# A change to a kernel

A Trainium2 kernel in raw Bass. Each change is traced through the code before it is run; then its result is given, and at the end why.

## The inputs

From the reference program:

~~~python
D_MODEL = 1024
BATCH = 1
SEQ = 512
DEPTH = 1
CHUNK = 64
N_META = 16
LEAD_PAD = 112
QBLOCK = 128
MIX_WIDTH = D_MODEL
RET_HEADS = 4
RET_DIM = MIX_WIDTH // 2 // RET_HEADS
DSA_HEADS = 8
DSA_OUT_DIM = MIX_WIDTH // 2 // DSA_HEADS
DSA_KV_DIM = 128
DSA_QK_DIM = DSA_KV_DIM
IDX_HEADS = 8
IDX_DIM = 64
DSA_TOPK_MAX = 256
ROPE_THETA = 10000.0
PEER_HEADS = 8
PEER_NKEYS = 128
PEER_N_EXPERTS = PEER_NKEYS * PEER_NKEYS
PEER_KEY_DIM = 256
PEER_TOPK = 16
PEER_BLOCK = 128
EPS = 1e-6
NEG = -1e30
SPLIT_SIZES = (RET_HEADS * RET_DIM,) * 4 + (DSA_HEADS * DSA_QK_DIM, DSA_KV_DIM, DSA_KV_DIM,
                                            IDX_HEADS * IDX_DIM, IDX_DIM, IDX_HEADS)
IN_WIDTH = sum(SPLIT_SIZES)
kernel_name = "hybrid_retention_dsa_peer_meta"
_drawn_inputs = setup_inputs
def setup_inputs(seed: int = 0) -> dict:
    key = jax.random.key(seed)
    ks = jax.random.split(key, 12)
    f32 = jnp.float32
    x = jax.random.normal(ks[0], (BATCH, SEQ, D_MODEL), f32)
    meta_tokens = jax.random.normal(ks[1], (N_META, D_MODEL), f32)
    norm_mix = 1.0 + 0.02 * jax.random.normal(ks[2], (DEPTH, D_MODEL), f32)
    w_in = jax.random.normal(ks[3], (DEPTH, D_MODEL, IN_WIDTH), f32) * D_MODEL ** -0.5
    w_uv = jax.random.normal(ks[4], (DEPTH, DSA_HEADS, DSA_KV_DIM, DSA_OUT_DIM), f32) * DSA_KV_DIM ** -0.5
    w_out = jax.random.normal(ks[5], (DEPTH, MIX_WIDTH, D_MODEL), f32) * MIX_WIDTH ** -0.5
    norm_ffn = 1.0 + 0.02 * jax.random.normal(ks[6], (DEPTH, D_MODEL), f32)
    peer_wq = jax.random.normal(ks[7], (DEPTH, D_MODEL, PEER_HEADS, PEER_KEY_DIM), f32) * D_MODEL ** -0.5
    peer_subkeys = jax.random.normal(ks[8], (DEPTH, PEER_HEADS, 2, PEER_NKEYS, PEER_KEY_DIM // 2), f32) * (PEER_KEY_DIM // 2) ** -0.5
    peer_u = jax.random.normal(ks[9], (DEPTH, PEER_N_EXPERTS, D_MODEL), f32) * D_MODEL ** -0.5
    peer_v = jax.random.normal(ks[10], (DEPTH, PEER_N_EXPERTS, D_MODEL), f32) * PEER_HEADS ** -0.5
    norm_final = 1.0 + 0.02 * jax.random.normal(ks[11], (D_MODEL,), f32)
    return {"x": x, "meta_tokens": meta_tokens, "norm_mix": norm_mix, "w_in": w_in,
            "w_uv": w_uv, "w_out": w_out, "norm_ffn": norm_ffn, "peer_wq": peer_wq,
            "peer_subkeys": peer_subkeys, "peer_u": peer_u, "peer_v": peer_v,
            "norm_final": norm_final}
def setup_inputs(seed=0):
    import zlib
    import numpy as np
    out = dict(_drawn_inputs(seed))
    spreads = {}
    factors = {}
    for name, (base, spread) in spreads.items():
        noise = np.random.default_rng([zlib.crc32(name.encode()), seed]).standard_normal(out[name].shape)
        drawn = base * np.exp(spread * noise) if base else spread * noise
        out[name] = __import__('jax').numpy.asarray(drawn.astype(out[name].dtype))
    for name, factor in factors.items():
        out[name] = (out[name] * factor).astype(out[name].dtype)
    return out
~~~

## The kernel

This version passes the check below. Parts that the changes do not touch are left out, as marked.

~~~python
from contextlib import ExitStack
import numpy as np
import concourse.bass as bass
from concourse import mybir
P = 128
D = 1024
KT = D // P
META = 16
FRAMES = 512
NB = FRAMES // P
ROWS = META + FRAMES
CHUNK = 64
RET_HEADS, RET_DIM = 4, 128
DSA_HEADS, DSA_DIM, DSA_OUT = 8, 128, 64
# ... lines 15 to 28 left out
AX = mybir.AxisListType
# ... lines 30 to 54 left out
def tables():
    f = np.float32
    pos = np.concatenate([np.arange(META, ROWS), np.arange(META)]).astype(f)
    out = {}
    for name, d in (("rope128", RET_DIM), ("rope64", IDX_DIM)):
# ... lines 60 to 65 left out
        t[:META, NB] = full[FRAMES:]
# ... lines 67 to 72 left out
    decay_meta = np.zeros((META, RET_HEADS, FRAMES), f)
    for h in range(RET_HEADS):
        decay[:, h] = np.where(seen, gamma[h] ** np.abs(n - m), 0.0) * RET_DIM ** -0.5
        decay_meta[:, h] = gamma[h] ** (n + META - np.arange(META)[:, None]) * RET_DIM ** -0.5
    out["decay"] = decay
    out["decay_meta"] = decay_meta
    out["ident"] = np.eye(P, dtype=f)
    out["iota"] = np.tile(np.arange(P, dtype=f), (P, 1))
    return out
def program(nc, io):
    with ExitStack() as ctx:
        in_phase, lasting = [], []
        def sem(name):
            in_phase.append(nc.alloc_semaphore(name))
            return in_phase[-1]
# ... lines 88 to 94 left out
        def sb(name, shape, dt=F32, c=None, side=None):
            return (c or ctx).enter_context(nc.sbuf_tensor(name, shape, dt, side=side))
        def sb_high(name, shape, dt=F32, c=None):
            return sb(name, shape, dt, c, "right")
        ident = sb("ident", [P, P])
        iota = sb("iota", [P, P])
        psum = ctx.enter_context(nc.psum_tensor("psum", [P, 8, 512], F32))
# ... lines 102 to 105 left out
        base = dict(nc=nc, io=io, sem=sem, sb=sb, psum=psum, ident=ident, iota=iota, gates_d=gates_d, acts_d=acts_d, acts_s=acts_s)
        with ExitStack() as rows_ctx:
# ... lines 108 to 111 left out
            stream = ExitStack()
# ... lines 113 to 117 left out
            st = dict(
                dq_t=sb("dq_t", [P, DSA_HEADS, FRAMES], c=stream),
                dk_t=sb("dk_t", [P, ROWS], c=stream),
                dv=sb("dv", [P, NB + 1, DSA_DIM], c=stream),
                bias=sb("sel_bias", [P, NB, ROWS], c=stream),
                gate=sb("gate", [P, NB, 512], c=stream),
            )
            st.update(rq_t=ret["rq_t"], rk_t=ret["rk_t"], rv=ret["rv"])
            with ExitStack() as c2:
# ... lines 127 to 129 left out
                with ExitStack() as c3:
                    normed_inputs(c3, hi, lo, mixed, st, ws, **base)
                with ExitStack() as c3:
                    project(c3, hi, lo, st, mixed, ws, **base)
            free_semaphores()
            ret["decay"] = sb_high("decay", [P, RET_HEADS, FRAMES], c=high)
            ret["decay_m"] = sb_high("decay_m", [META, RET_HEADS, FRAMES], c=high)
            ret["ret_scores"] = sb_high("ret_scores", [P, 2, NB + 1, FRAMES], c=high)
            heads = NB * DSA_HEADS
            ab = dict(
                sums=sb("ret_sums", [P, RET_HEADS, FRAMES], c=stream),
                stats=sb("ret_stats", [P, RET_HEADS, NB, 6], c=stream),
                moments=sb("ret_moments", [P, RET_HEADS, NB, 2], c=stream),
                rstd=sb("ret_rstd", [P, RET_HEADS, NB], c=stream),
                var=sb("ret_var", [P, RET_HEADS, NB], c=stream),
# ... lines 145 to 151 stand in the diff
                peak=sb("att_peak", [P, heads], c=stream),
                shift=sb("att_shift", [P, heads], c=stream),
                total=sb("att_total", [P, heads], c=stream),
                inv=sb("att_inv", [P, heads], c=stream),
                g_row=sb("g_ffn_row", [P, D], c=stream),
                mean=sb("ffn_mean", [P, NB], c=stream),
                rstd_f=sb("ffn_rstd", [P, NB], c=stream),
                step=sb("ffn_step", [P, NB], c=stream),
            )
            ss = sb("ss_ffn", [P, NB, 2], c=stream)
# ... lines 162 to 165 left out
            ws_out = WeightStream(stream, "out", sem, sb)
            stream.close()
            h2 = mixed
            with ExitStack() as c:
# ... lines 170 to 175 left out
                with ExitStack() as c3:
                    wq = TileStream(c3, "wq", lasting_sem, sb, psum, (0, 1), WQ_RING, WQ_RING)
                    mix_rows(ab, st, ret, mixed, x_hi, x_lo, ws_out, ss, wq, ut, g_row_d=g_row_d, **base)
# ... lines 179 to 187 left out
def normed_inputs(c, hi, lo, mixed, st, ws, **base):
    nc, io, sem, sb, psum = (base[x] for x in ("nc", "io", "sem", "sb", "psum"))
    ident, iota = base["ident"], base["iota"]
    spare = st["gate"][0:META].rearrange("p b n -> p (b n)")
    xm, xmn = spare[:, 0:D], spare[:, D:2 * D]
    pads = (st["rv"][:, 0], st["dv"][:, 0])
    xn = sb("xn_mix", [P, NB, D], c=c)
    gcol = sb("gcol_mix", [P, KT], c=c)
    mt = sb("mt_mix", [P, KT, META], c=c)
# ... lines 197 to 210 left out
    meta_turned = sem("meta_turned")
# ... lines 212 to 218 left out
    with nc.Block() as block:
        @block.sync
        def _(sp):
            sp.dma_start(ident[:], io["ident"]).then_inc(ident_in, 16)
# ... lines 223 to 240 left out
        def _(dve):
            def roots(g):
                cols = GROUPS[g]
                dve.wait_ge(squared, cols.stop)
                nc.vector.tensor_scalar(ss[:, cols], ss[:, cols], 1.0 / D, EPS, ALU.mult, ALU.add).then_inc(mean_done, 1)
                dve.wait_ge(root, g + 1)
                refine_rstd(nc, dve, refined, g, rstd[:, cols], ss[:, cols], step[:, cols])
            def scale_rows(b):
                nc.vector.tensor_scalar(xn[:, b], mixed[:, b], rstd[:, b + 1:b + 2], None, ALU.mult).then_inc(scaled, 1)
            nc.vector.memset(ss[:], 1.0).then_inc(ss_init, 1)
            roots(0)
            nc.vector.tensor_scalar(xmn, xm, rstd[0:META, 0:1], None, ALU.mult).then_inc(scaled, 1)
# ... lines 253 to 255 left out
            dve.wait_ge(meta_turned, 1)
            nc.vector.tensor_tensor(mt[:], psum[:, META_BANK, 0:KT * META].rearrange("p (k m) -> p k m", m=META),
                                    gcol[:].unsqueeze(2).broadcast_to([P, KT, META]), ALU.mult).then_inc(mt_done, 1)
            dve.wait_ge(mt_done, 1)
            nc.vector.tensor_copy(hi[:, :, 0:META], mt[:]).then_inc(mt_done, 1)
            dve.wait_ge(mt_done, 2)
            nc.vector.tensor_tensor(lo[:, :, 0:META], mt[:], hi[:, :, 0:META].bitcast(F32), ALU.subtract).then_inc(mt_done, 1)
# ... lines 263 to 265 left out
            for k in range(KT):
                dve.wait_ge(hi_done, k + 1)
                nc.vector.scalar_tensor_tensor(
                    out=lo[:, k, META:ROWS], in0=psum[:, k, :], scalar=gcol[:, k:k + 1],
                    in1=hi[:, k, META:ROWS].bitcast(F32), op0=ALU.mult, op1=ALU.subtract).then_inc(lo_done, 1)
        @block.scalar
        def _(act):
# ... lines 273 to 280 left out
            load_root_table(nc, sb, c, "mix", ident)
            act.wait_ge(ss_init, 1)
            act.wait_ge(meta_in, 16)
            nc.scalar.activation(xmn, xm, ACT.Square, accum_out=ss[0:META, 0:1]).then_inc(squared, 1)
# ... lines 285 to 293 left out
            for k in range(KT):
                act.wait_ge(turned, k + 1)
                nc.scalar.activation(hi[:, k, META:ROWS], psum[:, k, :], ACT.Copy,
                                     scale=gcol[:, k:k + 1]).then_inc(hi_done, 1)
        @block.tensor
        def _(pe):
            def turn(b, k):
                return nc.tensor.transpose(psum[:, k, b * P:(b + 1) * P], xn[:, b, k * P:(k + 1) * P], ident[:])
            def keep_busy(bank, n):
                for _ in range(n):
                    nc.tensor.transpose(psum[:, bank, 0:P], ident[:], ident[:])
# ... lines 305 to 311 left out
            last.then_inc(meta_turned, 1)
# ... lines 313 to 336 left out
    def __init__(self, c, name, sem, sb, ring=WRING):
# ... lines 338 to 345 left out
def load_unit(sp, ws, u, pieces):
    if u >= RAWRING:
        sp.wait_ge(ws.lo_done, u - RAWRING + 1)
    at = 0
    for src in pieces:
        w = src.shape[1]
        sp.dma_start(ws.raw[:, u % RAWRING, at:at + w], src).then_inc(ws.loaded[u % RAWRING], 16)
        at += w
def split_hi(nc, act, ws, u, loads, w):
# ... lines 355 to 357 left out
    nc.scalar.activation(ws.hi[:, u % ws.ring, 0:w], ws.raw[:, u % RAWRING, 0:w], ACT.Copy).then_inc(ws.hi_done, 1)
# ... lines 359 to 380 left out
def project(c, hi, lo, st, mixed, ws, nc, io, sem, sb, psum, ident, **_):
# ... lines 382 to 428 left out
    rounds_at, done, at = [[] for _ in outs], 0, first_round
# ... lines 430 to 449 left out
    with nc.Block() as block:
        @block.sync
        def _(sp):
            sp.dma_start(rope128[:], io["rope128"]).then_inc(tables_in, 16)
            sp.dma_start(rope64[:], io["rope64"]).then_inc(tables_in, 16)
            for u in range(KT, len(units)):
                load_unit(sp, ws, u, in_unit(io, u))
                if u == len(units) // 2:
                    sp.dma_start(mixed[:, NB - 1, 0:FRAMES], io["decay"][:, 0]).then_inc(first_decay_in, 16)
                    sp.dma_start(mixed[0:META, NB - 1, FRAMES:2 * FRAMES], io["decay_meta"][:, 0]).then_inc(first_decay_in, 16)
# ... lines 460 to 512 left out
        def dve_rotate(dve, i):
# ... lines 514 to 519 left out
            for src, heads, w, table, dst in rope_parts(name, b):
# ... lines 521 to 524 left out
                if heads == 1:
                    cos = table[0:r, b, 0].unsqueeze(1).broadcast_to([r, 2, half])
                    nc.vector.tensor_tensor(tc[:, 0], x[:, 0], cos, ALU.mult)
                    nc.vector.tensor_tensor(tss[:, 0, 0], x[:, 0, 1], table[0:r, b, 1], ALU.mult)
                    last = nc.vector.tensor_tensor(tss[:, 0, 1], x[:, 0, 0], table[0:r, b, 2], ALU.mult)
                else:
                    cos = table[0:r, b, 0].unsqueeze(1).unsqueeze(1).broadcast_to([r, heads, 2, half])
                    nc.vector.tensor_tensor(tc, x, cos, ALU.mult)
                    for t in range(2):
                        sin = table[0:r, b, 1 + t].unsqueeze(1).broadcast_to([r, heads, half])
                        last = nc.vector.tensor_tensor(tss[:, :, t], x[:, :, 1 - t], sin, ALU.mult)
            last.then_inc(cos_done, 1)
        def dve_add(dve, j):
# ... lines 538 to 543 left out
            if h == 0:
                nc.vector.tensor_scalar(r, relu[:, j % 4, 0:w], iw[:, b, 0:1], None, ALU.mult).then_inc(idx_added, 1)
            else:
                dve.wait_ge(idx_added, j - pieces(b)[0] + 1)
                nc.vector.scalar_tensor_tensor(out=r, in0=relu[:, j % 4, 0:w], scalar=iw[:, b, h:h + 1],
                                               in1=r, op0=ALU.mult, op1=ALU.add).then_inc(idx_added, 1)
        def dve_round(dve, q, t):
# ... lines 551 to 563 left out
            if t == ROUNDS - 1:
                nc.vector.tensor_scalar(r, r, TAKEN, NEG, ALU.not_equal, ALU.mult).then_inc(bias_done, 1)
# ... lines 566 to 584 left out
        def _(pool):
            u = KT
            pool.wait_ge(ws.lo_done, KT)
            for i, (ci, name, b) in enumerate(outs):
# ... lines 589 to 599 left out
                if name == "misc":
                    nc.gpsimd.tensor_tensor(rot[0:r, n % 2, 0:192], t_cos[0:r, n % 2, 0:192], t_sin[0:r, n % 2, 0:192], ALU.add)
                    nc.gpsimd.tensor_tensor(rot[0:r, n % 2, 192:256], t_cos[0:r, n % 2, 128:192],
                                            t_sin[0:r, n % 2, 128:192], ALU.add).then_inc(rot_done, 1)
                else:
                    nc.gpsimd.tensor_tensor(rot[0:r, n % 2, :], t_cos[0:r, n % 2, :], t_sin[0:r, n % 2, :],
                                            ALU.add).then_inc(rot_done, 1)
        @block.scalar
        def _(act):
            def copy_turned(i):
# ... lines 610 to 614 left out
                col = META + b * P if b < NB else 0
                if name == "misc":
                    nc.scalar.activation(st["dk_t"][:, col:col + r], bank[:, 0:r], ACT.Copy)
                    nc.scalar.activation(ik_t[:, col:col + r], bank[:, P:P + r], ACT.Copy).then_inc(turned_copied, 1)
                    return
                v = bank.rearrange("p (h n) -> p h n", n=P)[:, :, 0:r]
                if name == "rk":
                    dst = st["rk_t"][:, :, col:col + r]
                else:
                    tile, h0 = {"iq": (iq_t, 0), "dq0": (st["dq_t"], 0), "dq1": (st["dq_t"], 4), "rq": (st["rq_t"], 0)}[name]
                    dst = tile[:, h0:h0 + 4, b * P:(b + 1) * P]
                nc.scalar.activation(dst, v, ACT.Copy).then_inc(turned_copied, 1)
            def copy_plain(i):
# ... lines 628 to 631 left out
                if name == "rg":
                    nc.scalar.activation(st["gate"][:, b], bank, ACT.Silu).then_inc(copied, 1)
                elif name == "rv":
                    nc.scalar.activation(st["rv"][0:r, slot], bank[0:r], ACT.Copy).then_inc(copied, 1)
                else:
                    act.wait_ge(cos_done, nrot[i] + 1)
                    if b < NB:
                        nc.scalar.activation(iw[:, b], bank[:, 256 + IDX_DIM:MISC_W], ACT.Copy,
                                             scale=float(IDX_HEADS ** -0.5 * IDX_DIM ** -0.5))
                    nc.scalar.activation(st["dv"][0:r, slot], bank[0:r, P:2 * P], ACT.Copy).then_inc(copied, 1)
# ... lines 642 to 664 left out
def refine_rstd(nc, dve, refined, n, rstd, var, step):
    at = 5 * n
    nc.vector.reciprocal(rstd, rstd).then_inc(refined, 1)
    dve.wait_ge(refined, at + 1)
    nc.vector.tensor_tensor(step, rstd, rstd, ALU.mult).then_inc(refined, 1)
    dve.wait_ge(refined, at + 2)
    nc.vector.tensor_tensor(step, step, var, ALU.mult).then_inc(refined, 1)
    dve.wait_ge(refined, at + 3)
    nc.vector.tensor_scalar(step, step, -0.5, 1.5, ALU.mult, ALU.add).then_inc(refined, 1)
    dve.wait_ge(refined, at + 4)
    nc.vector.tensor_tensor(rstd, rstd, step, ALU.mult).then_inc(refined, 1)
    dve.wait_ge(refined, at + 5)
def mix_rows(ab, st, ret, mixed, x_hi, x_lo, ws, ss, wq, ut, nc, io, sem, sb, psum, ident, g_row_d, **_):
    decay, decay_m, ret_scores = ret["decay"], ret["decay_m"], ret["ret_scores"]
    rq_t, rk_t, rv = ret["rq_t"], ret["rk_t"], ret["rv"]
# ... lines 680 to 685 stand in the diff
    tables_in = [sem(f"decay_in{h}") for h in range(RET_HEADS)]
    meta_in = sem("decay_meta_in")
    uv_in = sem("uv_in")
    g_turned = sem("g_row_turned")
    g_in = sem("g_row_in")
    padded = sem("meta_padded")
# ... lines 692 to 700 left out
    normed = sem("ret_normed")
    gated = sem("ret_gated")
    att_scored = sem("att_scored")
    mask_done = sem("att_mask_done")
    shift_done = sem("att_shift_done")
# ... lines 706 to 711 stand in the diff
    inv_done = sem("att_inv_done")
    att_done = sem("att_done")
    m_turned = sem("m_turned")
    m_hi_done = sem("m_hi_done")
    m_lo_done = sem("m_lo_done")
# ... lines 717 to 729 left out
    UNITS = NB * DSA_HEADS
    STEPS = UNITS + 4
    scale = float(DSA_DIM ** -0.5)
    HALF = KT // 2
    T_BANK, NORM_BANKS = 5, (2, 4, 6, 7, 5)
# ... lines 735 to 738 left out
    LATE_ROOT = DSA_HEADS
# ... lines 740 to 742 left out
    def keys(j):
        return slice(0, META) if j == 0 else slice(META + (j - 1) * P, META + j * P)
    def sums_bank(h):
        return h if h < LAST_HEAD else LAST_SUMS
    def block_of(i):
        return ORDER[i // DSA_HEADS]
# ... lines 749 to 756 left out
    def filler(i):
        if i == UNITS + 1:
            return LAST, 0
        p, s = divmod(i - (DSA_HEADS + 3), DSA_HEADS)
        return (p, s) if 0 <= p < LAST else (None, None)
    with nc.Block() as block:
        @block.sync
        def _(sp):
            def load_w(u):
                half, k = divmod(SLOT_OF.index(u), KT)
# ... lines 767 to 774 left out
            sp.dma_start(w_uv[:], io["w_uv"]).then_inc(uv_in, 16)
            with nc.allow_non_contiguous_dma("one row of gains"):
                sp.dma_start(g_row_d.rearrange("o (k p) -> p (o k)", p=P), io["norm_ffn"]).then_inc(g_turned, 16)
            for u in range(RAWRING):
                load_w(u)
            sp.wait_ge(g_turned, 16)
            sp.dma_start(g_row[:], g_row_d[0:1, :].broadcast_to([P, D])).then_inc(g_in, 16)
            for u in range(RAWRING, 2 * KT):
# ... lines 783 to 789 stand in the diff
            for t in range(2, 4):
                wq.load(sp, io["peer_wq"], t)
            sp.wait_ge(projected, 2 * NB)
            for t in range(2):
# ... lines 794 to 801 stand in the diff
                for j in range(NB + 1):
                    i = h * (NB + 1) + j
                    if i >= 4:
                        pe.wait_ge(decayed, i - 3)
                    m, q0 = (META if j == 0 else P), queries(j)
                    nc.tensor.matmul(psum[0:m, 4 + i % 4, 0:FRAMES - q0], rk_t[:, h, keys(j)],
                                     rq_t[:, h, q0:FRAMES], start=True, stop=True).then_inc(scored, 1)
            def weigh(h, blocks):
                pe.wait_ge(decayed, (h + 1) * (NB + 1))
                for b in blocks:
                    for j in range(b + 2):
                        at = b * P - queries(j)
                        last = nc.tensor.matmul(psum[:, sums_bank(h), b * P:(b + 1) * P], ret_scores[:, h % 2, j, at:at + P],
# ... lines 815 to 818 left out
            def scores(i):
                b, h = block_of(i), i % DSA_HEADS
# ... lines 821 to 825 left out
                for x in range(n):
                    last = nc.tensor.matmul(psum[:, 2 * (i % 2) + x, 0:w], st["dq_t"][:, h, b * P:(b + 1) * P],
                                            st["dk_t"][:, x * w:(x + 1) * w], start=True, stop=True)
                last.then_inc(att_scored, 1)
            def turn_probs(i):
                b = block_of(i)
# ... lines 832 to 839 stand in the diff
                last.then_inc(probs_turned, 1)
            def values(i):
                b = block_of(i)
# ... lines 843 to 852 stand in the diff
                if h == 0 and p:
                    pe.wait_ge(att_done, p)
# ... lines 855 to 861 stand in the diff
                    pe.wait_ge(m_lo_done, n)
                if r:
# ... lines 864 to 869 stand in the diff
                last.then_inc(m_turned, 1)
            def project_half(p, half, r):
                if r == 0 and p:
                    pe.wait_ge(added, 2 * (p - 1) + half + 1)
                pe.wait_ge(m_lo_done, 2 * p + r + 1)
# ... lines 875 to 882 left out
            def turn_normed(p):
                pe.wait_ge(scaled, p + 1)
                for r in range(2):
# ... lines 886 to 888 left out
                    for x in range(HALF):
                        k = r * HALF + x
                        last = nc.tensor.transpose(psum[:, NORM_BANKS[n % 5], x * P:(x + 1) * P],
                                                   xn[p][:, k * P:(k + 1) * P], ident[:])
# ... lines 893 to 910 left out
                if h + 1 == LAST_HEAD:
                    scores(0)
                if h < LAST_HEAD:
                    weigh(h, range(NB))
            weigh(LAST_HEAD, range(NB - 1))
# ... lines 916 to 926 stand in the diff
                    turn_probs(i - 2)
                p, s = filler(i)
                if s == 0:
                    turn_mixed(p, 0)
                if s == 1:
# ... lines 932 to 955 left out
        def _(dve):
            def decays(h):
                table, table_m = mixed[:, LAST, 0:FRAMES], mixed[0:META, LAST, FRAMES:2 * FRAMES]
# ... lines 959 to 962 left out
                for j in range(NB + 1):
# ... lines 964 to 967 left out
                    m, w = (META if j == 0 else P), FRAMES - queries(j)
                    nc.vector.tensor_tensor(ret_scores[0:m, h % 2, j, 0:w], psum[0:m, 4 + i % 4, 0:w],
                                            (table if j else table_m)[:, 0:w], ALU.mult).then_inc(decayed, 1)
# ... lines 971 to 977 left out
            def variance(g):
                hs = HEAD_GROUPS[g]
                dve.wait_ge(moments_done, hs.stop * NB)
                nc.vector.tensor_scalar(var[:, hs], moments[:, hs, :, 1], EPS, None, ALU.add).then_inc(var_done, 1)
            def inverse_roots(g):
                hs = HEAD_GROUPS[g]
                dve.wait_ge(root, g + 1)
                refine_rstd(nc, dve, refined, g, rstd[:, hs], var[:, hs], ab["ret_step"][:, hs])
            def normalize(h):
                hcols = slice(h * P, (h + 1) * P)
                for b in range(NB):
                    nc.vector.tensor_scalar(mixed[:, b, hcols], sums[:, h, b * P:(b + 1) * P], moments[:, h, b, 0:1],
                                            rstd[:, h, b:b + 1], ALU.subtract, ALU.mult).then_inc(normed, 1)
            def gate_head(h):
                hcols = slice(h * P, (h + 1) * P)
                dve.wait_ge(normed, (h + 1) * NB)
                nc.vector.tensor_tensor(mixed[:, :, hcols], mixed[:, :, hcols], st["gate"][:, :, hcols],
                                        ALU.mult).then_inc(gated, 1)
            def mask(i):
# ... lines 997 to 999 left out
                if i >= 3:
                    dve.wait_ge(exp_done, i - 2)
                nc.vector.tensor_tensor_reduce(out=split(masked[:, i % 3, 0:w], b), in0=in_bank(i),
                                               in1=split(st["bias"][:, b, 0:w], b), scale=1.0, scalar=TAKEN,
                                               op0=ALU.add, op1=ALU.max, accum_out=peak[:, i:i + 1]).then_inc(mask_done, 1)
                dve.wait_ge(mask_done, i + 1)
                nc.vector.tensor_scalar(shift[:, i:i + 1], peak[:, i:i + 1], -scale, None, ALU.mult).then_inc(shift_done, 1)
            def copy_probs(i):
                b = block_of(i)
# ... lines 1009 to 1024 stand in the diff
                                        ALU.mult).then_inc(att_done, 1)
            def low_mixed(p, r):
                dve.wait_ge(m_hi_done, 2 * p + r + 1)
                ks = slice(r * HALF, (r + 1) * HALF)
                nc.vector.tensor_tensor(x_lo[:, ks, cols(p)], psum[:, T_BANK, :].rearrange("p (k n) -> p k n", n=P),
                                        x_hi[:, ks, cols(p)].bitcast(F32), ALU.subtract).then_inc(m_lo_done, 1)
            def add_rows(p, half):
# ... lines 1032 to 1034 left out
                nc.vector.tensor_tensor(mixed[:, b, dcols], psum[:, 1 + 2 * half, :], mixed[:, b, dcols],
                                        ALU.add).then_inc(added, 1)
            def reciprocal_roots(g):
                ps = slice(LAST, NB) if g else slice(0, LAST)
                dve.wait_ge(squared, 2 * NB if g else 2 * LAST)
                nc.vector.tensor_tensor(mean[:, ps], ss[:, ps, 0], ss[:, ps, 1], ALU.add).then_inc(summed_up, 1)
                dve.wait_ge(summed_up, g + 1)
                nc.vector.tensor_scalar(mean[:, ps], mean[:, ps], 1.0 / D, EPS, ALU.mult, ALU.add).then_inc(mean_done, 1)
            def refine(g):
                ps = slice(LAST, NB) if g else slice(0, LAST)
                dve.wait_ge(ffn_root, g + 1)
                refine_rstd(nc, dve, refined, 2 + g, rstd_f[:, ps], mean[:, ps], ab["step"][:, ps])
            def scale_rows(p):
                if p == 0:
                    dve.wait_ge(g_in, 16)
                nc.vector.scalar_tensor_tensor(out=xn[p], in0=mixed[:, ORDER[p]], scalar=rstd_f[:, p:p + 1], in1=g_row[:],
                                               op0=ALU.mult, op1=ALU.mult).then_inc(scaled, 1)
# ... lines 1052 to 1057 left out
            dve.wait_ge(padded, 1)
# ... lines 1059 to 1071 left out
            for i in range(STEPS):
                if 0 < i < UNITS:
                    mask(i)
                p, s = filler(i - 1)
                if s == 0:
                    low_mixed(p, 0)
                if s == 2:
# ... lines 1079 to 1084 stand in the diff
                    finish((i - 3) // DSA_HEADS - 1)
                if 2 <= i < UNITS + 2:
                    copy_probs(i - 2)
                if i == 2:
                    statistics(LAST_HEAD)
# ... lines 1090 to 1124 left out
        def _(act):
            def high_mixed(p, r):
                act.wait_ge(m_turned, 2 * p + r + 1)
                nc.scalar.activation(x_hi[:, r * HALF:(r + 1) * HALF, cols(p)],
                                     psum[:, T_BANK, :].rearrange("p (k n) -> p k n", n=P), ACT.Copy).then_inc(m_hi_done, 1)
# ... lines 1130 to 1137 left out
            def high_normed(p, r):
                act.wait_ge(n_turned, 2 * p + r + 1)
                nc.scalar.activation(x_hi[:, r * HALF:(r + 1) * HALF, cols(p)],
                                     psum[:, NORM_BANKS[(2 * p + r) % 5], :].rearrange("p (k n) -> p k n", n=P),
                                     ACT.Copy).then_inc(n_hi_done, 1)
            def copy_sums(h):
                act.wait_ge(summed, h + 1)
                nc.scalar.activation(sums[:, h], psum[:, sums_bank(h), :], ACT.Copy).then_inc(sums_copied, 1)
            def ret_sqrt(g):
                hs = HEAD_GROUPS[g]
                act.wait_ge(var_done, g + 1)
                nc.scalar.activation(rstd[:, hs], var[:, hs], ACT.Sqrt).then_inc(root, 1)
            def exponentials(i):
                w = key_width(block_of(i))
# ... lines 1152 to 1157 stand in the diff
            for h in range(LAST_HEAD):
                for u in range(2 * h, 2 * h + 2):
                    split_hi(nc, act, ws, u, seen[u], 512)
                copy_sums(h)
                if h + 2 == LAST_HEAD:
# ... lines 1163 to 1165 left out
            nc.scalar.activation(ab["unused"][:], ident[:, 0:1], ACT.Exp)
            for i in range(STEPS):
                if 0 < i < UNITS:
                    exponentials(i)
                if i == 1:
# ... lines 1171 to 1176 stand in the diff
                        act.wait_ge(upped, i - 4)
                    nc.scalar.activation(out_t[:, (i - 3) % 2], psum[:, 6, 0:P], ACT.Copy).then_inc(out_copied, 1)
                for u in range(2 * i - 11, 2 * i - 9):
                    if EARLY_W <= u < 2 * KT:
                        split_hi(nc, act, ws, u, seen[u], 512)
# ... lines 1182 to 1186 left out
                if UNITS <= i < UNITS + LAST:
                    for half in range(2):
                        square(i - UNITS, half)
# ... lines 1190 to 1205 left out
class TileStream:
# ... lines 1207 to 1212 left out
        self.bank = [psum[:, b, :] for b in banks]
# ... lines 1214 to 1222 left out
    def split_hi(self, nc, act, n):
# ... lines 1224 to 1226 left out
        nc.scalar.activation(self.hi[:, n % self.slots], self.raw[:, n % self.raws], ACT.Copy).then_inc(self.hi_done, 1)
# ... lines 1228 to 1231 left out
    def product(self, nc, pe, x_hi, x_lo, n, slot, first, bank=None):
# ... lines 1233 to 1260 left out
def route(c, x_hi, x_lo, places, expert, gates, zeroed, wq, ut, nc, io, sem, sb, psum, ident, iota, gates_d, acts_d, acts_s, **_):
# ... lines 1262 to 1319 left out
    with nc.Block() as block:
        @block.sync
        def _(sp):
# ... lines 1323 to 1327 left out
            def store_zeros(x):
                rows = slice(x * ZERO_ROWS, (x + 1) * ZERO_ROWS)
                sp.dma_start(gates_d[:, rows], zeros[:].unsqueeze(1).broadcast_to([P, ZERO_ROWS, DENSE])).then_inc(zeroed, 16)
# ... lines 1331 to 1382 left out
        def _(act):
            def split_q(j):
                wq.split_hi(nc, act, j)
            def copy_q(j):
# ... lines 1387 to 1391 left out
                nc.scalar.activation(q_t[:, g % 2 * G + x], bank, ACT.Copy).then_inc(wq.bank_read, 1)
            def copy_scores(n):
# ... lines 1394 to 1396 left out
                nc.scalar.activation(s[:, n % 2].rearrange("p g m -> p (g m)"), psum[:, 2 + n % 4, :],
                                     ACT.Copy).then_inc(s_copied, 1)
# ... lines 1399 to 1431 left out
        def _(dve):
# ... lines 1433 to 1479 left out
            def take(b):
                for t in range(2):
                    dve.wait_ge(hit_done, b + 1)
                    nc.vector.tensor_tensor(hit[:, t], hit[:, t],
                                            idx_b[:, b % 2, :, t].unsqueeze(2).broadcast_to([P, PEER_HEADS, K, K]),
                                            ALU.mult).then_inc(mul_done, 1)
            def sums(b):
# ... lines 1487 to 1492 left out
                nc.vector.tensor_tensor(picked[:, b % 2].rearrange("p t h k -> p (t h k)"), whole[:, :, 0], whole[:, :, 1],
                                        ALU.add).then_inc(picked_done, 1)
                dve.wait_ge(picked_done, b + 1)
            def addresses(b):
# ... lines 1497 to 1501 left out
                nc.vector.scalar_tensor_tensor(out=number, in0=i2, scalar=float(P), in1=i1,
                                               op0=ALU.mult, op1=ALU.add).then_inc(placed, 1)
# ... lines 1504 to 1600 left out
def experts(c, x_hi, x_lo, acc, places, expert, gates, zeroed, ut, dn, ss, rstd, g_final, g_final_in, nc, io, sem, sb, psum, ident, iota, gates_d,
# ... lines 1602 to 1646 left out
    with nc.Block() as block:
        @block.vector
        def _(dve):
            def total_gate(m, b, j):
                if m >= 2:
                    dve.wait_ge(totalled, m - 1)
                nc.vector.scalar_tensor_tensor(out=dn.same[:, j % 2], in0=expert[:, b], scalar=expert[:, b, j:j + 1],
                                               in1=gates[:, b].rearrange("p h k -> p (h k)"), op0=ALU.is_equal,
                                               op1=ALU.mult, accum_out=dn.total[:, b, j:j + 1]).then_inc(totalled, 1)
            def product(e):
# ... lines 1657 to 1661 left out
                nc.vector.tensor_tensor(dn.coef[:, e % 2], dn.act_in[:, i], dn.gate_in[:, i], ALU.mult).then_inc(coef_done, 1)
# ... lines 1663 to 1668 left out
            def weigh(body):
                cols = slice(body * BODY, (body + 1) * BODY)
                dve.wait_ge(picked_in[body % 2], 16 * BODY * (body // 2 + 1))
                nc.vector.tensor_tensor(dn.weight[:, cols], dn.picked[:, cols],
                                        gates[:, NB - 1].rearrange("p h k -> p (h k)")[:, cols], ALU.mult).then_inc(weighed, 1)
                dve.wait_ge(weighed, body + 1)
            def add_row(j):
# ... lines 1676 to 1680 left out
                nc.vector.scalar_tensor_tensor(out=into, in0=dn.rows[:, r], scalar=dn.weight[:, j:j + 1], in1=into,
                                               op0=ALU.mult, op1=ALU.add).then_inc(row_added, 1)
            def add_half(n, half):
# ... lines 1684 to 1688 left out
                nc.vector.tensor_tensor(acc[:, b, dcols], more, acc[:, b, dcols], ALU.add).then_inc(acc_done, 1)
            def mean_square(n):
# ... lines 1691 to 1693 left out
                nc.vector.tensor_tensor(mean, ss[:, b, 0:1], ss[:, b, 1:2], ALU.add).then_inc(summed_up, 1)
                dve.wait_ge(summed_up, n + 1)
                nc.vector.tensor_scalar(mean, mean, 1.0 / D, EPS, ALU.mult, ALU.add).then_inc(mean_done, 1)
# ... lines 1697 to 1700 left out
            def scale_rows(n):
# ... lines 1702 to 1704 left out
                for half in range(2):
                    dcols = slice(half * 512, half * 512 + 512)
                    nc.vector.scalar_tensor_tensor(out=acc[:, b, dcols], in0=acc[:, b, dcols], scalar=rstd[:, 1, b:b + 1],
                                                   in1=g_final[:, dcols], op0=ALU.mult, op1=ALU.mult).then_inc(scaled, 1)
# ... lines 1709 to 1773 left out
        def _(act):
# ... lines 1775 to 1779 left out
            def split_down(e):
# ... lines 1781 to 1784 left out
                nc.scalar.activation(dn.v_hi[:, i], dn.v_raw[:, e % RAW], ACT.Copy).then_inc(v_hi_done, 1)
                act.wait_ge(coef_done, e + 1)
                nc.scalar.activation(dn.c_hi[:, i], dn.coef[:, e % 2], ACT.Copy).then_inc(c_hi_done, 1)
# ... lines 1788 to 1805 left out
        def _(sp):
# ... lines 1807 to 1834 left out
            sp.dma_start(g_final[:], io["norm_final"][0:1, :].broadcast_to([P, D])).then_inc(g_final_in, 16)
# ... lines 1836 to 1918 left out
~~~

## The check

Each version is built for the chip and then run in the instruction-level simulator with its race detector on. The run must end, and the outputs must be finite and agree with the reference within bounds. A version can fail by a data race, a semaphore race, a deadlock, NaN or inf, wrong values, a read of memory that it has not written, or a refusal by the build. The simulator fills memory that was never written with NaN and refuses most reads of bytes that still belong to an earlier tile.

## Change 1, to the kernel above

~~~diff
--- before.py
+++ after.py
@@ -145,7 +145,12 @@
                 ret_step=sb("ret_step", [P, RET_HEADS, NB], c=stream),
                 masked=sb("att_masked", [P, 3, ROWS], c=stream),
                 probs=sb("att_probs", [P, 3, ROWS], c=stream),
-                probs_t=sb("att_probs_t", [P, 2, NB + 1, P], c=stream),
+                probs_t=sb("att_probs_t", [P, 2, NB, P], c=stream),
+                meta_probs=sb("att_meta_probs", [P, 2, P], c=stream),
+                meta_t=sb("att_meta_t", [P, P], c=stream),
+                meta_w=sb("att_meta_w", [P, DSA_HEADS, DSA_OUT], c=stream),
+                dv_meta_t=sb("att_dv_meta_t", [P, DSA_HEADS, META], c=stream),
+                own_head=sb("att_own_head", [P, DSA_HEADS], c=stream),
                 out_t=sb("att_out_t", [P, 2, P], c=stream),
                 w_uv=sb("w_uv", [P, DSA_HEADS, DSA_OUT], c=stream),
                 unused=sb("unused_exp", [P, 1], c=stream),
@@ -680,6 +685,8 @@
     sums, stats, moments, rstd, var = ab["sums"], ab["stats"], ab["moments"], ab["rstd"], ab["var"]
     masked, probs, probs_t, out_t, w_uv = ab["masked"], ab["probs"], ab["probs_t"], ab["out_t"], ab["w_uv"]
     peak, shift, total, inv, g_row = ab["peak"], ab["shift"], ab["total"], ab["inv"], ab["g_row"]
+    meta_probs, meta_t, meta_w, dv_meta_t, own_head = (
+        ab[x] for x in ("meta_probs", "meta_t", "meta_w", "dv_meta_t", "own_head"))
     mean, rstd_f = ab["mean"], ab["rstd_f"]
     raw_rows = ws.raw[:].rearrange("p r n -> p (r n)").rearrange("p (r d) -> p r d", d=D)
     xn = [raw_rows[:, 0], raw_rows[:, 1]] + [x[:].rearrange("p r n -> p (r n)")[:, 0:D] for x in (masked, probs)]
@@ -706,6 +713,15 @@
     exp_done = sem("att_exp_done")
     probs_turned = sem("att_probs_turned")
     probs_copied = sem("att_probs_copied")
+    dv_meta_turned = sem("dv_meta_turned")
+    dv_meta_copied = sem("dv_meta_copied")
+    own_head_done = sem("own_head_done")
+    meta_product = sem("meta_w_product")
+    meta_w_done = sem("meta_w_done")
+    meta_gathered = sem("meta_probs_gathered")
+    meta_turned = sem("meta_probs_turned")
+    meta_copied = sem("meta_probs_copied")
+    meta_added = sem("meta_added")
     valued = sem("att_valued")
     out_copied = sem("att_out_copied")
     upped = sem("att_upped")
@@ -783,7 +799,7 @@
                 load_w(u)
             for p in range(LAST):
                 load_rows(p)
-            sp.wait_ge(upped, UNITS)
+            sp.wait_ge(meta_added, NB)
             for t in range(2):
                 wq.load(sp, io["peer_wq"], t)
             load_rows(LAST)
@@ -794,8 +810,14 @@
                 ut.load(sp, io["peer_u"], t)
         @block.gpsimd
         def _(pool):
-            nc.gpsimd.memset(ret_scores[:, :, 0, :], 0.0)
-            nc.gpsimd.memset(probs_t[:, :, 0, :], 0.0).then_inc(padded, 1)
+            nc.gpsimd.memset(ret_scores[:, :, 0, :], 0.0).then_inc(padded, 1)
+            for i in range(UNITS):
+                p, h = divmod(i, DSA_HEADS)
+                pool.wait_ge(exp_done, i + 1)
+                if h == 0 and p >= 2:
+                    pool.wait_ge(meta_turned, p - 1)
+                nc.gpsimd.tensor_copy(meta_probs[:, p % 2, h * META:(h + 1) * META],
+                                      probs[:, i % 3, 0:META]).then_inc(meta_gathered, 1)
         @block.tensor
         def _(pe):
             def ret_score(h):
@@ -832,8 +854,6 @@
                 pe.wait_ge(exp_done, i + 1)
                 if i:
                     pe.wait_ge(probs_copied, i)
-                meta_bank, at = (5, 0) if b == NB - 1 else (4, (b + 1) * P)
-                nc.tensor.transpose(psum[0:META, meta_bank, at:at + P], probs[:, i % 3, 0:META], ident[:])
                 for j in range(b + 1):
                     last = nc.tensor.transpose(psum[:, 4, j * P:(j + 1) * P],
                                                probs[:, i % 3, META + j * P:META + (j + 1) * P], ident[:])
@@ -843,10 +863,25 @@
                 pe.wait_ge(probs_copied, i + 1)
                 if i:
                     pe.wait_ge(out_copied, i)
-                for j in range(b + 2):
-                    last = nc.tensor.matmul(psum[:, 6, 0:P], st["dv"][:, j], probs_t[:, i % 2, j, :],
-                                            start=(j == 0), stop=(j == b + 1))
+                for j in range(b + 1):
+                    last = nc.tensor.matmul(psum[:, 6, 0:P], st["dv"][:, j + 1], probs_t[:, i % 2, j, :],
+                                            start=(j == 0), stop=(j == b))
                 last.then_inc(valued, 1)
+            def turn_dv_meta():
+                nc.tensor.transpose(psum[:, T_BANK, 0:META], st["dv"][0:META, 0], ident[0:META, 0:META]).then_inc(dv_meta_turned, 1)
+            def weigh_dv_meta():
+                pe.wait_ge(dv_meta_copied, 1)
+                nc.tensor.matmul(psum[:, T_BANK, :], dv_meta_t[:].rearrange("p h k -> p (h k)"),
+                                 w_uv[:].rearrange("p h d -> p (h d)"), start=True, stop=True).then_inc(meta_product, 1)
+            def turn_meta(p):
+                pe.wait_ge(meta_gathered, (p + 1) * DSA_HEADS)
+                nc.tensor.transpose(psum[:, 6, P:2 * P], meta_probs[:, p % 2], ident[:]).then_inc(meta_turned, 1)
+            def add_meta(p):
+                pe.wait_ge(meta_copied, p + 1)
+                if p == 0:
+                    pe.wait_ge(meta_w_done, 1)
+                nc.tensor.matmul(psum[:, 7, :], meta_t[:], meta_w[:].rearrange("p h d -> p (h d)"),
+                                 start=False, stop=True).then_inc(meta_added, 1)
             def up(i):
                 p, h = divmod(i, DSA_HEADS)
                 pe.wait_ge(out_copied, i + 1)
@@ -855,7 +890,7 @@
                 if i == 0:
                     pe.wait_ge(sums_copied, RET_HEADS)
                 nc.tensor.matmul(psum[:, 7, h * DSA_OUT:(h + 1) * DSA_OUT], out_t[:, i % 2], w_uv[:, h],
-                                 start=True, stop=True).then_inc(upped, 1)
+                                 start=(h == 0), stop=False).then_inc(upped, 1)
             def turn_mixed(p, r):
                 b, n = ORDER[p], 2 * p + r
                 if n:
@@ -864,6 +899,8 @@
                     pe.wait_ge(att_done, p + 1)
                 else:
                     pe.wait_ge(gated, RET_HEADS)
+                if n == 0:
+                    pe.wait_ge(meta_w_done, 1)
                 for x in range(HALF):
                     k = r * HALF + x
                     last = nc.tensor.transpose(psum[:, T_BANK, x * P:(x + 1) * P], mixed[:, b, k * P:(k + 1) * P], ident[:])
@@ -916,11 +953,18 @@
             scores(1)
             weigh(LAST_HEAD, range(NB - 1, NB))
             pe.wait_ge(uv_in, 16)
+            turn_dv_meta()
             for i in range(STEPS):
                 if 1 < i < UNITS:
                     scores(i)
                 if i >= 4:
                     up(i - 4)
+                if i >= DSA_HEADS + 3 and (i - 3) % DSA_HEADS == 0:
+                    add_meta((i - 3) // DSA_HEADS - 1)
+                if i == 3:
+                    weigh_dv_meta()
+                if i >= DSA_HEADS + 2 and (i - 2) % DSA_HEADS == 0:
+                    turn_meta((i - 2) // DSA_HEADS - 1)
                 if 3 <= i < UNITS + 3:
                     values(i - 3)
                 if 2 <= i < UNITS + 2:
@@ -1009,16 +1053,26 @@
                 dve.wait_ge(probs_turned, i + 1)
                 if i >= 2:
                     dve.wait_ge(valued, i - 1)
-                meta_bank, at = (5, 0) if b == NB - 1 else (4, (b + 1) * P)
-                nc.vector.tensor_copy(probs_t[0:META, i % 2, 0, :], psum[0:META, meta_bank, at:at + P])
-                nc.vector.tensor_copy(probs_t[:, i % 2, 1:b + 2, :],
+                nc.vector.tensor_copy(probs_t[:, i % 2, 0:b + 1, :],
                                       psum[:, 4, 0:(b + 1) * P].rearrange("p (j n) -> p j n", n=P)).then_inc(probs_copied, 1)
+            def copy_dv_meta():
+                nc.vector.tensor_reduce(own_head[:], ident[:].rearrange("p (h k) -> p h k", k=META),
+                                        AX.X, ALU.add).then_inc(own_head_done, 1)
+                dve.wait_ge(dv_meta_turned, 1)
+                nc.vector.tensor_copy(dv_meta_t[:], psum[:, T_BANK, 0:META].unsqueeze(1).broadcast_to([P, DSA_HEADS, META])
+                                      ).then_inc(dv_meta_copied, 1)
+            def own_heads():
+                dve.wait_ge(own_head_done, 1)
+                dve.wait_ge(meta_product, 1)
+                nc.vector.tensor_tensor(meta_w[:], psum[:, T_BANK, :].rearrange("p (h d) -> p h d", d=DSA_OUT),
+                                        own_head[:].unsqueeze(2).broadcast_to([P, DSA_HEADS, DSA_OUT]),
+                                        ALU.mult).then_inc(meta_w_done, 1)
             def finish(p):
                 hs = slice(p * DSA_HEADS, (p + 1) * DSA_HEADS)
                 dve.wait_ge(exp_done, (p + 1) * DSA_HEADS)
                 nc.vector.reciprocal(inv[:, hs], total[:, hs]).then_inc(inv_done, 1)
                 dve.wait_ge(inv_done, p + 1)
-                dve.wait_ge(upped, (p + 1) * DSA_HEADS)
+                dve.wait_ge(meta_added, p + 1)
                 nc.vector.tensor_tensor(mixed[:, ORDER[p], MIX:D].rearrange("p (h d) -> p h d", d=DSA_OUT),
                                         psum[:, 7, :].rearrange("p (h d) -> p h d", d=DSA_OUT),
                                         inv[:, hs].unsqueeze(2).broadcast_to([P, DSA_HEADS, DSA_OUT]),
@@ -1079,6 +1133,9 @@
                     low_mixed(p, 1)
                 if i == 1:
                     inverse_roots(0)
+                    copy_dv_meta()
+                if i == 4:
+                    own_heads()
                 if i == LATE_ROOT + 1:
                     inverse_roots(1)
                 if i >= DSA_HEADS + 3 and (i - 3) % DSA_HEADS == 0:
@@ -1152,6 +1209,7 @@
                 act.wait_ge(shift_done, i + 1)
                 if i >= 3:
                     act.wait_ge(probs_turned, i - 2)
+                    act.wait_ge(meta_gathered, i - 2)
                 nc.scalar.activation(probs[:, i % 3, 0:w], masked[:, i % 3, 0:w], ACT.Exp, bias=shift[:, i:i + 1],
                                      scale=scale, accum_out=total[:, i:i + 1]).then_inc(exp_done, 1)
             nc.scalar.activation(ab["unused"][:], ident[:, 0:1], ACT.Exp)
@@ -1171,6 +1229,12 @@
                     copy_sums(LAST_HEAD)
                 if i == LATE_ROOT:
                     ret_sqrt(1)
+                if i >= DSA_HEADS + 2 and (i - 2) % DSA_HEADS == 0:
+                    p = (i - 2) // DSA_HEADS - 1
+                    act.wait_ge(meta_turned, p + 1)
+                    if p:
+                        act.wait_ge(meta_added, p)
+                    nc.scalar.activation(meta_t[:], psum[:, 6, P:2 * P], ACT.Copy).then_inc(meta_copied, 1)
                 if 3 <= i < UNITS + 3:
                     act.wait_ge(valued, i - 2)
                     if i >= 5:
~~~

### Trace

1. The hunks, in order.
- Allocations: `probs_t` goes from NB+1 to NB key slots. `meta_probs`, `meta_t`, `meta_w`, `dv_meta_t` and `own_head` are new in `stream`.
- Names are unpacked and nine semaphores are added.
- SP: `upped >= UNITS` becomes `meta_added >= NB`.
- Pool: the memset of `probs_t` goes, and 32 gather copies come.
- PE `turn_probs`: the meta transpose into bank 5 or 4 goes.
- PE `values`: keys only, bank 6 columns 0:128. New `turn_dv_meta` and `weigh_dv_meta` (bank 5), `turn_meta` (bank 6, columns 128:256), `add_meta` (bank 7).
- `up`: `start=(h == 0)`. `turn_mixed` waits `meta_w_done`. The PE loop gets the new calls.
- DVE: `copy_probs` is reduced, `copy_dv_meta` and `own_heads` are new, `finish` waits `meta_added`.
- ACT: `exponentials` waits `meta_gathered`, and a copy of bank 6 into `meta_t` is added.

2. Space. `probs_t` loses 2*128*4 = 1024 bytes per partition. The new tiles add 1024 + 512 + 2048 + 512 + 32 = 4128. The net growth is 3104 bytes. The total cannot be formed from the printed lines.

3. Algebra. `meta_probs` column h*16+k holds head h, meta key k, for each query, and `turn_meta` makes it [(h k), q]. `own_head` sums `ident` over 16 columns per h, so row r has a 1 at h = r//16. `weigh_dv_meta` contracts the 128 values dims: [(h k), (h d)], 128 by 512, one bank. The product with `own_head` is block diagonal. `add_meta` gives [q, (h d)], the layout of `up`. Does `values` still match its keys? `dv[:, j + 1]` with `probs_t[..., j]`, j = 0..b: yes, consistent with the shifted slots.

4. Accumulation in bank 7. Only h = 0 starts. The Trainium skill's PSUM page states that a first matmul clears the bits of the whole bank in the quadrants written, and that later ones overwrite where the bit is clear. Heads 1..7 write disjoint 64-column pieces, so each overwrites; `add_meta` then finds all 512 columns set and adds. For p >= 1, h = 0 waits `att_done, p`, so the previous result has been read. The values are right.

5. Bank 5. `weigh(LAST_HEAD, ...)` waits for all `decayed` increments, so the retention reads of bank 5 are over before `turn_dv_meta`. DVE reads after `dv_meta_turned`, PE writes after `dv_meta_copied`, DVE reads after `meta_product`, and `turn_mixed` with n = 0 waits `meta_w_done`. The old meta transposes into bank 5 are gone. This chain is complete.

6. Pool gather. Unit i reads `probs[:, i % 3, 0:16]` after `exp_done >= i + 1`. ACT reuses the slot at i+3 after `meta_gathered >= i + 1`. Slot p % 2 of `meta_probs`: p = 2 (unit 16) waits `meta_turned >= 1`, the turn of p = 0. All 128 columns are written when PE sees (p+1)*8. SBUF operands only, legal on that engine. `padded` is now raised by the `ret_scores` memset; nothing reads an unwritten `probs_t` slot, because `values` stops at j = b, as does the copy.

7. Can the engines block each other? First trip, i = 10: PE `up(6)` needs ACT's out copy from step 9; `turn_meta(0)` needs units 0..7 gathered, exp of step 7. ACT at step 10 needs `meta_turned >= 1`. PE at i = 11 runs `up(7)`, then `add_meta(0)` waits for ACT's step-10 copy. DVE `finish(0)` at i = 11 waits `meta_added >= 1`. A middle trip, i = 18: ACT waits `meta_added >= 1`, from PE step 11. Last: i = 34 turns p = 3, i = 35 adds it; STEPS is 36. Also DVE step 4 waits `meta_product` from PE step 3, which waits on DVE step 1. No cycle appears.

8. Bank 6 before `turn_meta`. At i = 10 the last write to columns 0:128 is `values(6)`, from step 9. `up(6)` on PE waits `out_copied >= 7`, so ACT's read of that bank has completed before `turn_meta(0)` writes. This side is closed by `pe.wait_ge(out_copied, i + 1)` in `up`.

9. Bank 6 after `turn_meta`. ACT is released by `act.wait_ge(meta_turned, p + 1)` and reads `psum[:, 6, P:2 * P]` on all 128 partitions. PE's next call in the same step is `values(7)`, which writes `psum[:, 6, 0:P]`. Is it held until ACT has read? Its waits are `probs_copied >= 8` and `out_copied >= 7`. The first comes from DVE step 9, the second from ACT step 9. Neither includes the ACT meta copy of step 10. `meta_copied` is awaited only in `add_meta`, at step 11, after `values(7)` and `turn_probs(8)`.

10. So PE writes bank 6 while ACT reads the same bank in the same four quadrants, with no order in either direction for `values(7)`. The bytes are disjoint (columns 0:128 and 128:256), so the data of the copy is not overwritten; the start flag clears bits only, not data. But the skill's PSUM page says a different address in one bank and quadrant still collides, raises an error and can spoil the read, and that guarding must go by bank. The case recurs at i = 18, 26 and 34 with `values(15)`, `values(23)`, `values(31)`.

11. Would schedule hide it? Both `values(7)` waits can be met long before, since `out_copied >= 7` was already awaited by `up(6)` and the probabilities were copied at DVE step 9. PE therefore follows the transpose with the matmul directly, while ACT begins on the transpose's completion. Overlap is the normal case. The printed kernel orders such pairs elsewhere: in `copy_plain`, ACT waits `cos_done`, which DVE's reading raises, before reading other columns of that bank.

12. The remaining buffers. `meta_t` is rewritten after `meta_added >= p`. Turning p+1 into bank 6 follows `add_meta(p)`, which waited `meta_copied`. SP's reuse wait `meta_added >= NB` comes after the final `up` in PE order, so it covers `upped` as well.

13. Weighing. Values, counts, slots and flags hold. The one open access is ACT's read of bank 6 against `values(i-3)` at steps 10, 18, 26 and 34, unordered on every schedule. The doubt left is whether the check counts disjoint columns of one bank. The expected failure is a PSUM bank conflict, reported as a data race.

Verdict before the run: it fails with a data race (chance of passing: 24 in 100).

### Result

The version failed with a data race.

~~~text
PsumBankConflict: PSUM bank conflict (core 0): Activation READ(psum) and the earlier PE WRITE(psum) both use PSUM bank 6, partitions 0-31, and nothing orders them: the earlier instruction is PE instruction #1231 and engine Activation is only synchronized with PE instructions through #1227.
Prior Instruction I-3128 :  PE Matmult out=[dt.float32@psum_set+3072:[[4096, 128], [1, 128]]] in=[dt.float32@att_probs_t_set+896:[[1024, 128], [1, 128]], dt.float32@dv_set+512:[[640, 128], [1, 128]]] start_tensor_calc=False stop_tensor_calc=True tile_size=(128, 128) tile_position=(0, 0)  update:S[att_valued]++1
Current Instruction I-4500 : ACT Activation wait:S[meta_probs_turned]>=1 out=[dt.float32@att_meta_t_set:[[128, 128], [1, 128]]] in=[dt.float32@psum_set+3200:[[4096, 128], [1, 128]], 0, 1, 0] func=ActivationFunctionType.Copy  update:S[meta_probs_copied]++1
~~~

## Trying a fix

Step 9 found this. The message's PE write, `psum_set+3072` from `att_probs_t_set+896` and `dv_set+512`, is the last product of `values(7)`; the Activation read at 3200 copies `turn_meta(0)`. `values(8p+7)` must wait for `meta_copied` p+1, which orders the pair by bank without delaying `turn_meta`.

~~~diff
--- before.py
+++ after.py
@@ -864,4 +864,6 @@
                 if i:
                     pe.wait_ge(out_copied, i)
+                if i % DSA_HEADS == DSA_HEADS - 1:
+                    pe.wait_ge(meta_copied, i // DSA_HEADS + 1)
                 for j in range(b + 1):
                     last = nc.tensor.matmul(psum[:, 6, 0:P], st["dv"][:, j + 1], probs_t[:, i % 2, j, :],
~~~

Units 7, 15, 23 and 31 now write bank 6 only after the meta copy has read it. The new wait could close a cycle, but the copy needs `turn_meta(p)` and `add_meta(p - 1)`, both earlier on PE, and the exponential before it needs scores already issued and probabilities already gathered. Banks 5 and 7 have their own waits. The left-out lines leave a doubt: the larger allocations shift tiles that later prefetches may overlap. Chance of passing: 84 in 100.

The patched version passed the check.

The pass shows that holding `values` for units 7, 15, 23 and 31 until `meta_copied` removes the conflict, and that the new wait closes no cycle; the patched version was not run on a chip. It also settles the forecast's doubt about shifted tiles for this check. The patch cures the fault. Calling `turn_meta` after `values` in the same step is another place to mend, not run.

## Why change 1 failed

By the PSUM page of the Trainium skill, two engines must be ordered by bank and quadrant, whatever columns they touch. In the attention steps before the change, `values` wrote bank 6 and ACT's copy into `out_t` read it, and the waits on `valued` and `out_copied` ordered them. The change added `turn_meta` and ACT's copy into `meta_t` on the same bank, and nothing ordered that copy against the `values` products that PE issues next. A run on the chip would be spoiled if the two overlap: the page says a TensorE write against a ScalarE read raises `PSUM_COLLISION`, and the read mostly returns wrong data (not run).

The trace in hindsight. The verdict was right. Steps 9 and 10 decided it, and they hold. The recount gives 3104 bytes of growth, nine semaphores and steps 10, 18, 26 and 34. In step 11, "Overlap is the normal case" is a guess: the message shows a missing order, with the PE write earlier, and no timing. Its `copy_plain` comparison rests partly on left-out lines of `dve_rotate`. The result settles the doubt of step 13: disjoint columns of one bank do count for the check. The patched version passed, and no further fault showed.

To carry over. When a change puts a second use into spare columns of a PSUM bank, list every access by another engine to the same bank and quadrants and find the wait, or chain of waits, that orders each pair, because disjoint columns in the same bank and quadrant still conflict.
